# A change to a kernel

A Trainium2 kernel in raw Bass. Each change is traced through the code before it is run; then its result is given, and at the end why.

## The inputs

From the reference program:

~~~python
D_MODEL = 1024
BATCH = 1
SEQ = 512
DEPTH = 1
D_MIX = D_MODEL
SB_HEADS = 8
SB_HEAD_DIM = 64
SB_WIDTH = SB_HEADS * SB_HEAD_DIM
RW_HEADS = 8
RW_HEAD_DIM = 64
RW_WIDTH = RW_HEADS * RW_HEAD_DIM
LORA_W = 64
LORA_A = 64
LORA_G = 128
RW_IN = 3 * RW_WIDTH + LORA_W + LORA_A + LORA_G
SB_IN = 3 * SB_WIDTH
N_IN = SB_IN + RW_IN
Q_BLOCK = 128
N_GROUPS = 4
EXPERTS_PER_GROUP = 8
N_EXPERTS = N_GROUPS * EXPERTS_PER_GROUP
TOP_K_IN_GROUP = 2
D_EXPERT = 256
RMS_EPS = 1e-6
GN_EPS = 64e-5
HEAD_DIM = 64
A_Q_HEADS = 8
A_KV_HEADS = 2
A_WINDOW = 128
B_GROUPS = ((128, 1), (512, 4), (2048, 16))
B_HEADS_PER_GROUP = 8
A_WIDTH = A_Q_HEADS * HEAD_DIM
B_WIDTH = B_HEADS_PER_GROUP * HEAD_DIM
N_BRANCHES = 2
N_BUCKETS = 32
MAX_DISTANCE = 1024
REL_HEADS = A_Q_HEADS + len(B_GROUPS) * B_HEADS_PER_GROUP
IN_WIDTH = sum(PROJ_SIZES)
EPS = 1e-6
NEG_INF = -1e30
_drawn_inputs = setup_inputs
def setup_inputs(seed=0):
    out = dict(first_inputs(seed))
    for name, value in second_inputs(seed + 1).items():
        if name != "x":
            out[name + "_2"] = value
    return out
def setup_inputs(seed=0):
    import zlib
    import numpy as np
    out = dict(_drawn_inputs(seed))
    spreads = {}
    factors = {'sb_out_g': 3.172,
     'rw_w2': 4.104,
     'rw_a0': 3.041,
     'rw_k_k': 3.72,
     'rw_k_a': 4.116,
     'rw_ln_w': 3.579,
     'rw_ln_b': 4.055,
     'router_grp_b': 6.473,
     'router_exp_b': 5.078,
     'final_norm_g': 2.838,
     'norm_gain_2': 8.0,
     'q_norm_a_2': 8.0,
     'k_norm_a_2': 8.0,
     'q_norm_b_2': 8.0,
     'k_norm_b_2': 8.0,
     'sink_a_2': 8.0,
     'b_merge_2': 8.0}
    for name, (base, spread) in spreads.items():
        noise = np.random.default_rng([zlib.crc32(name.encode()), seed]).standard_normal(out[name].shape)
        drawn = base * np.exp(spread * noise) if base else spread * noise
        out[name] = jnp.asarray(drawn.astype(out[name].dtype))
    for name, factor in factors.items():
        out[name] = (out[name] * factor).astype(out[name].dtype)
    return out
~~~

## The kernel

This version passes the check below. Parts that the changes do not touch are left out, as marked.

~~~python
from contextlib import ExitStack
import numpy as np
import concourse.bass as bass
from concourse import mybir
F32 = mybir.dt.float32
F32R = mybir.dt.float32r
I32 = mybir.dt.int32
ALU = mybir.AluOpType
ACT = mybir.ActivationFunctionType
AX_X = mybir.AxisListType.X
P = 128
S = 512
# ... lines 13 to 18 left out
FT = HW // P
# ... lines 20 to 27 left out
CH = 64
NC = S // CH
LEVELS = 6
# ... lines 31 to 33 left out
DE = 256
# ... lines 35 to 67 left out
    def sem(self, name):
        self.own.append(self.nc.alloc_semaphore(name))
        return self.own[-1]
# ... lines 71 to 76 left out
def make_masks(pool, made, const):
# ... lines 78 to 95 left out
    for l in range(LEVELS):
        m = 1 << l
        lv = wide[:, l, :]
# ... lines 99 to 107 left out
        step(pool.tensor_copy(const["level"][b:b + CH, :, :], wide[b:b + CH, :, b:b + CH]))
        step(pool.tensor_copy(const["chunk_causal"][b:b + CH, :, :], cm[b:b + CH, :, b:b + CH]))
        step(pool.tensor_copy(const["eye"][b:b + CH, :], const["ident"][b:b + CH, b:b + CH]))
class Setup:
    def __init__(self, s, A, const, bank):
        self.A, self.const, self.bank = A, const, bank
# ... lines 114 to 129 left out
        const, ident = self.const, self.const["ident"]
# ... lines 131 to 153 left out
        const, par = self.const, self.const["par"]
# ... lines 155 to 162 left out
class Features:
    def __init__(self, s, tag, src, scale, gain, dst, const, banks, diag):
        self.src, self.scale, self.gain, self.dst, self.const, self.banks = src, scale, gain, dst, const, banks
# ... lines 166 to 185 left out
    def low(self, dve, k):
        dve.wait_ge(self.high_st, k + 1)
        dve.scalar_tensor_tensor(out=self.dst[1][:, k, :], in0=self.banks[k % len(self.banks)][:, :], scalar=self.gain_col(k),
                                 in1=self.dst[0][:, k, :], op0=ALU.mult, op1=ALU.subtract).then_inc(self.low_st, 1)
UNIT = 256
# ... lines 191 to 194 left out
class EarlyFeatures:
    def __init__(self, s, A, const, um, tmp, banks, H, made):
        self.made = made
        self.A, self.const, self.um, self.tmp, self.banks, self.H = A, const, um, tmp, banks, H
# ... lines 199 to 210 left out
    def make_starts(self, pool):
        pool.memset(self.starts[:, :], 1.0).then_inc(self.started, 1)
        pool.wait_ge(self.started, 1)
        pool.memset(self.starts[:, 0:S:CH], 0.0).then_inc(self.started, 1)
# ... lines 215 to 342 left out
            def _(sp):
                sp.wait_ge(setup.padded, 1)
                setup.load(sp, 0, 8)
                wts.load(sp, 0)
                setup.load(sp, 8, len(PARAM_ROWS))
                wts.load(sp, 1)
                for i in range(2, NU):
                    wts.load(sp, i)
                    if i == 3:
                        early.load(sp)
# ... lines 353 to 400 left out
            def _(pool):
                setup.make(pool)
                make_masks(pool, masks_made, const)
                early.make_starts(pool)
# ... lines 405 to 500 left out
class SplitWeights:
# ... lines 502 to 506 left out
        self.tag, self.part = tag, None
# ... lines 508 to 512 left out
        self.part = [[p[:, i] for i in range(2)] for p in both]
# ... lines 514 to 520 left out
    def split_high(self, act, n):
# ... lines 522 to 529 left out
        act.activation(self.part[0][n % 2], self.slot(n), ACT.Copy).then_inc(self.high, 1)
    def split_low(self, dve, n):
# ... lines 532 to 536 left out
        dve.tensor_tensor(self.part[1][n % 2], self.slot(n), self.part[0][n % 2],
                          ALU.subtract).then_inc(self.low, 1)
# ... lines 539 to 544 left out
def stick_breaking(nc, const, qk, v, raw, um, R, H):
# ... lines 546 to 548 left out
    with Scope(nc) as s:
# ... lines 550 to 578 left out
        with nc.Block() as block:
            @block.tensor
            def _(pe):
# ... lines 582 to 620 left out
                for f in range(FT):
                    if f >= 2:
                        pe.wait_ge(bonus_st, f - 1)
                    pe.matmul(avt[f % 2][:, :], const["heads"][:, :], R["bonus"][:, f, :], start=True, stop=True).then_inc(bz, 1)
# ... lines 625 to 639 left out
            def _(dve):
                def softplus(h):
                    dve.wait_ge(l_ready, h + 1)
                    if h >= 2:
                        dve.wait_ge(suf_ready, 3 * (h - 1))
                    dve.scalar_tensor_tensor(out=spl[:, h % 2, :], in0=zt[h % 2][:, 0:N], scalar=0.0, in1=ln[:, h % 2, :],
                                             op0=ALU.max, op1=ALU.add).then_inc(sp_ready, 1)
                def mask(h):
                    z, neg = zt[h % 2], const["neg_causal"][:, :]
                    last = z[:, S:S + 2 * 3 * P].rearrange("p (a n) -> p a n", a=2)[:, :, 0:P]
                    for n, (d, m) in enumerate(((z[:, 2 * S:2 * S + P], neg), (last, twice(neg)), (z[:, 0:P], neg))):
                        dve.wait_ge(suf_ready, 3 * h + n + 1)
                        dve.tensor_tensor(d, d, m, ALU.add).then_inc(neg_ready, 1)
                dve.tensor_tensor(R["bh"][:, :, :], R["bh"][:, :, :], H["cum"], ALU.mult).then_inc(steps, 1)
                for f in range(FT):
                    dve.wait_ge(bz, f + 1)
                    dve.tensor_tensor(R["bonus"][:, f, :], avt[f % 2][:, :], vT[:, f, :], ALU.mult).then_inc(bonus_st, 1)
                mid = R["mid"].rearrange("p (f c) -> p f c", c=NC)
                dve.tensor_tensor(R["step"], mid[:, :, 0:NC - 1], mid[:, :, 1:NC], ALU.mult).then_inc(steps, 1)
                softplus(0)
                for h in range(NH):
                    mask(h)
                    if h + 1 < NH:
                        softplus(h + 1)
                norm.scale(dve, 0)
                norm.scale(dve, 1)
            @block.gpsimd
            def _(pool):
                for h in range(NH):
                    pool.wait_ge(sp_ready, h + 1)
                    sp, a = spl[:, h % 2, :], acc[:, h % 2, :]
                    for d in diagonals(sp):
                        pool.tensor_tensor(d, d, twice(const["causal"][:, 0, :]), ALU.mult).then_inc(masked, 1)
                    pool.wait_ge(masked, 2 * (h + 1))
                    pool.tensor_tensor(a[:, 0:P], blk(sp, 2, 3), blk(sp, 3), ALU.add).then_inc(summed, 1)
                    pool.tensor_tensor(a[:, P:2 * P], blk(sp, 1, 2, 3), blk(sp, 2, 2, 3), ALU.add).then_inc(summed, 1)
                    pool.wait_ge(summed, 3 * h + 1)
                    pool.tensor_tensor(a[:, 2 * P:3 * P], blk(sp, 1, 3), a[:, 0:P], ALU.add).then_inc(summed, 1)
# ... lines 678 to 718 left out
        self.const, self.x, self.first = const, x, tiles[0]
# ... lines 720 to 739 left out
        dve.scalar_tensor_tensor(out=self.x[:, f, :], in0=self.x[:, f, :], scalar=par_col(self.const, PARAM_AT["sb_out_g"] + f),
                                 in1=self.rs[:, i, :], op0=ALU.mult, op1=ALU.mult).then_inc(self.scaled, 1)
def rwkv_chunks(nc, A, const, um, R, scratch, heads):
    G = 2 * TT
    vT = um[:, 2 * FT:3 * FT, :]
    with Scope(nc) as s:
# ... lines 746 to 753 stand in the diff
        sc_bank = l_bank
        kk_st = s.sem("kk_tokens_stored")
        tok_ready, tok_st = s.sem("tokens_turned"), s.sem("tokens_stored")
        sc_ready, sc_st = s.sem("scores_ready"), s.sem("scores_stored")
        bv_ready, bv_st = s.sem("bv_ready"), s.sem("bv_stored")
        u_ready, u_st = s.sems("u_ready", 2), s.sems("u_stored", 2)
        xu_ready, ux_ready = s.sems("xu_ready", 2), s.sems("ux_ready", 2)
        x_st, xt_st = s.sems("x_stored", 2), s.sems("xt_stored", 2)
        gh_ready, gh_st = s.sem("gh_ready"), s.sem("gh_stored")
        qo_ready, mn_ready = s.sem("q_o_ready"), s.sem("m_n_ready")
        q_st, o_st, m_st, n_st = s.sem("q_stored"), s.sem("o_stored"), s.sem("m_stored"), s.sem("n_stored")
        norm = HeadNorm(s, const, heads, (2, 3))
# ... lines 766 to 771 stand in the diff
            return row.rearrange("p (c h t) -> p c h t", h=2, t=CH)[:, :, h, :]
        with nc.Block() as block:
            @block.sync
            def _(sp):
                sp.dma_start(R["g2"], A["rw_g2"][0]).then_inc(g2_in, 16)
                sp.wait_ge(g2_in, 16)
            @block.tensor
            def _(pe):
                def scores(f):
# ... lines 781 to 784 left out
                    for r in range(2):
                        if f % 2:
                            pe.wait_ge(sc_st, 4 * (f - 1) + 2 * r + 2)
                        for p in (2 * r, 2 * r + 1):
                            for j, src in enumerate((R["bh"], R["kh"])):
                                for h, hs in halves:
                                    for odd in range(2):
                                        at = (p % 2) * 4 * CH + j * 2 * CH
                                        m = pe.matmul(sc_bank[r][odd][hs, at:at + 2 * CH], src[head(odd), f, p * P + h * CH:p * P + (h + 1) * CH],
                                                      R["kr"][head(odd), :, TT * f + p, hs], start=True, stop=True)
                        m.then_inc(sc_ready, 1)
                def turn_tokens(f):
                    for p in range(TT):
# ... lines 798 to 804 left out
                        for j, src in enumerate((R["kr"][:, 0, i, :], vT[:, f, ps], R["bh"][:, f, ps], R["kh"][:, f, ps])):
                            m = pe.transpose(f_bank[p % 2][:, j * P:(j + 1) * P], src, ident)
                        m.then_inc(tok_ready, 1)
                def key_values(f):
# ... lines 809 to 814 left out
                    if f >= 2:
                        pe.wait_ge(bv_st, f - 1)
                        pe.wait_ge(m_st, 2 * (f - q))
                        pe.wait_ge(n_st, f - q)
                    for g in range(G):
                        for h, hs in halves:
# ... lines 821 to 847 stand in the diff
                    pe.wait_ge(xt_st[q], LEVELS * (f // 2 + 1))
                    pe.wait_ge(bv_st, f + 1)
                    for r in range(2):
                        for g in range(4 * r, 4 * r + 4):
                            for h, hs in halves:
                                m = pe.matmul(bank[r][hs, (g % 4) * P:(g % 4 + 1) * P], xt[hs, q, g, :], tok[hs, q, g // 2, KK:BV + 1, head(g)],
                                              start=True, stop=True)
                        m.then_inc(gh_ready, 1)
                def outputs(f):
                    q = f % 2
                    bank = f_bank if q else l_bank[0]
                    pe.wait_ge(gh_st, 2 * f + 2)
                    for g in range(G):
                        p, at = g // 2, (g // 2) * 2 * CH
                        for h, hs in halves:
                            qo = bank[h][head(g), at:at + 2 * CH]
                            pe.matmul(qo[:, 0:CH], gh[hs, q, g, 0, :], sc[hs, q, g, 1, :], start=True, stop=True)
                            pe.matmul(qo[:, CH:2 * CH], gh[hs, q, g, 1, :], sc[hs, q, g, 1, :], start=True, stop=False)
                            m = pe.matmul(qo[:, CH:2 * CH], tok[hs, q, p, V, head(g)], sc[hs, q, g, 3, :], start=False, stop=True)
                    m.then_inc(qo_ready, 1)
                def states(f):
# ... lines 869 to 872 left out
                    for g in range(G):
                        p, at = g // 2, (g // 2) * 2 * HD
                        for h, hs in halves:
                            mn = s_bank[h][head(g), at:at + 2 * HD]
                            pe.matmul(mn[:, 0:HD], gh[hs, q, g, 0, :], tok[hs, q, p, B, head(g)], start=True, stop=True)
                            pe.matmul(mn[:, HD:2 * HD], tok[hs, q, p, B, head(g)], gh[hs, q, g, 1, :], start=True, stop=False)
                            m = pe.matmul(mn[:, HD:2 * HD], tok[hs, q, p, K, head(g)], tok[hs, q, p, V, head(g)], start=False, stop=True)
# ... lines 880 to 886 left out
                for i in range(FT // 2):
# ... lines 888 to 894 left out
                    states(f)
                    outputs(f + 1)
                    if more:
                        scores(f + 2)
                    states(f + 1)
                    if more:
# ... lines 901 to 906 stand in the diff
                    for p in range(TT):
                        i = TT * f + p
                        act.wait_ge(tok_ready, i + 1)
                        if f >= 2:
                            act.wait_ge(mn_ready, f - 1)
                        bank = f_bank[p % 2][:, :].rearrange("p (j n) -> p j n", j=4)
# ... lines 913 to 917 left out
                def store_corrections(f):
                    bank = l_bank[1] if f % 2 else f_bank
                    for r in range(2):
                        act.wait_ge(gh_ready, 2 * f + r + 1)
                        act.activation(gh[:, f % 2, 4 * r:4 * r + 4, :, :].rearrange("p g k n -> p (g k n)"), bank[r][:, :], ACT.Copy,
                                       scale=-1.0).then_inc(gh_st, 1)
                def store_outputs(f):
                    bank = f_bank if f % 2 else l_bank[0]
                    for h, hs in halves:
                        act.wait_ge(q_st, 2 * f + h + 1)
                        act.activation(by_half(R["o"][:, f, :], h), bank[h][:, :].rearrange("p (c k t) -> p c k t", c=TT, k=2)[:, :, 1, :],
                                       ACT.Copy).then_inc(o_st, 1)
                def store_states(f):
                    for h, hs in halves:
                        act.wait_ge(m_st, 2 * f + h + 1)
                        for p in range(TT):
                            c, at = 2 * p + h, p * 2 * HD + HD
                            ins = act.activation(R["mn"][:, NC * f + c, 1, :], s_bank[h][:, at:at + HD], ACT.Copy,
                                                 scale=R["step"][:, f, c:c + 1] if c < NC - 1 else 1.0)
# ... lines 937 to 958 left out
            def _(dve):
                def mask_scores(f):
                    mask = const["chunk_causal"][:, :, :].rearrange("p k t -> p (k t)").unsqueeze(1).to_broadcast([P, 2, 4 * CH])
                    for r in range(2):
                        dve.wait_ge(sc_ready, 2 * f + r + 1)
                        if f >= 2:
                            dve.wait_ge(mn_ready, f - 1)
                        for odd in range(2):
                            g = 4 * r + odd
                            dve.tensor_tensor(sc[:, f % 2, g:g + 3:2, :, :].rearrange("p g k t -> p g (k t)"),
                                              sc_bank[r][odd][:, :].rearrange("p (g x) -> p g x", g=2), mask, ALU.mult).then_inc(sc_st, 1)
# ... lines 970 to 993 stand in the diff
                    for h, hs in halves:
                        dve.tensor_tensor(by_half(R["q"][:, f, :], h), bank[h][:, :].rearrange("p (c k t) -> p c k t", c=TT, k=2)[:, :, 0, :],
                                          R["kr"][:, 1, TT * f:TT * (f + 1), hs], ALU.add).then_inc(q_st, 1)
                def finish_states(f):
                    dve.wait_ge(mn_ready, f + 1)
                    for h, hs in halves:
                        dve.tensor_tensor(R["mn"][:, NC * f + h:NC * (f + 1):2, 0, :],
                                          s_bank[h][:, :].rearrange("p (c k n) -> p c k n", c=TT, k=2)[:, :, 0, :],
                                          eye[:, :].unsqueeze(1).to_broadcast([P, TT, HD]), ALU.add).then_inc(m_st, 1)
# ... lines 1003 to 1017 left out
def rwkv_output(nc, const, um, R, mixT, next_w):
    with Scope(nc) as s:
# ... lines 1020 to 1033 left out
        mn = R["mn"][:, :, :, :].rearrange("p (f c) k n -> p f c k n", c=NC)
        def state(c, f):
            return mn[:, f, 0, 1, :] if c == 1 else st[:, c, f, :]
        with nc.Block() as block:
            @block.sync
            def _(sp):
                for n in range(2):
                    next_w.load(sp, n)
            @block.tensor
            def _(pe):
                for c in range(1, NC - 1):
                    for f in range(FT):
                        if c > 1:
                            pe.wait_ge(zs, FT * (c - 2) + f + 1)
                        for b in (0, HD):
                            m = pe.matmul(z_bank[f][b:b + HD, 0:HD], R["mn"][b:b + HD, f * NC + c, 0, :],
                                          state(c, f)[b:b + HD, :], start=True, stop=True)
                        m.then_inc(step_ready, 1)
                    if c <= FT:
                        if c > 2:
                            pe.wait_ge(gate_st, c - 2)
                        pe.matmul(g_bank[(c - 1) % 2][:, :], R["g2"][:, (c - 1) * P:c * P], um[:, 3 * FT + 1, :],
                                  start=True, stop=True).then_inc(gate_ready, 1)
                pe.wait_ge(zs, FT * (NC - 2))
                for j in range(FT + 2):
                    if j < FT:
                        if j >= 2:
                            pe.wait_ge(o_st, j - 1)
                        for c in range(1, NC):
                            for b in (0, HD):
                                m = pe.matmul(o_bank[j % 2][b:b + HD, c * CH:(c + 1) * CH], state(c, j)[b:b + HD, :],
                                              R["q"][b:b + HD, j, c * CH:(c + 1) * CH], start=True, stop=True)
                        m.then_inc(o_ready, 1)
                    if 0 <= j - 1 < FT:
# ... lines 1068 to 1071 left out
                        pe.matmul(m_bank[i % 2][:, :], const["heads"][:, :], R["o"][:, i, :], start=True, stop=True).then_inc(mean, 1)
# ... lines 1073 to 1079 left out
            def _(dve):
                for c in range(1, NC - 1):
                    for f in range(FT):
                        dve.wait_ge(step_ready, FT * (c - 1) + f + 1)
                        dve.scalar_tensor_tensor(out=state(c + 1, f), in0=z_bank[f][:, 0:HD], scalar=R["step"][:, f, c:c + 1],
                                                 in1=mn[:, f, c, 1, :], op0=ALU.mult, op1=ALU.add).then_inc(zs, 1)
                w, bcol = PARAM_AT["rw_ln_w"], PARAM_AT["rw_ln_b"]
                for j in range(FT + 2):
                    if j < FT:
                        dve.wait_ge(o_ready, j + 1)
                        o = R["o"][:, j, CH:S]
                        dve.tensor_tensor(o, o_bank[j % 2][:, CH:S], o, ALU.add).then_inc(o_st, 1)
                    if 0 <= j - 1 < FT:
# ... lines 1093 to 1097 left out
                        dve.scalar_tensor_tensor(out=xc[:, i % 2, :], in0=m_bank[i % 2][:, :], scalar=-1.0 / HD,
                                                 in1=R["o"][:, i, :], op0=ALU.mult, op1=ALU.add).then_inc(cent, 1)
                    if 0 <= j - 2 < FT:
# ... lines 1101 to 1107 left out
                        dve.scalar_tensor_tensor(out=y, in0=y, scalar=par_col(const, bcol + i), in1=R["bonus"][:, i, :],
# ... lines 1109 to 1111 left out
                        dve.tensor_tensor(mixT[:, FT + i, :], y, R["gate"][:, i, :], ALU.mult).then_inc(fin, 1)
            @block.scalar
            def _(act):
                act.preload_act_table_set("natural_log_exp_and_others")
                for f in range(FT):
                    act.wait_ge(gate_ready, f + 1)
                    act.activation(R["gate"][:, f, :], g_bank[f % 2][:, :], ACT.Copy).then_inc(gate_st, 1)
                for i in range(FT):
                    act.wait_ge(cent, i + 1)
                    if i >= 2:
                        act.wait_ge(var, i - 1)
                    act.activation(sq[:, i % 2, :], xc[:, i % 2, :], ACT.Square).then_inc(sqd, 1)
                    act.wait_ge(var, i + 1)
                    if i >= 2:
                        act.wait_ge(fin, 3 * (i - 2) + 1)
                    act.activation(rs[:, i % 2, :], v_bank[i % 2][:, :], ACT.Ln, scale=1.0 / HD, bias=const["gn_eps"][:, :]).then_inc(lg, 1)
                    act.wait_ge(lg, i + 1)
                    act.activation(rs[:, i % 2, :], rs[:, i % 2, :], ACT.Exp, scale=-0.5).then_inc(rstd, 1)
def out_projection(nc, const, wts, xT, h, tag, out=None, early=None):
    NU = len(wts.cols)
    with Scope(nc) as s:
# ... lines 1133 to 1143 left out
        with nc.Block() as block:
# ... lines 1145 to 1204 left out
            def _(act):
                for k in range(KC):
                    act.activation(x[0][k], xT[:, k, :], ACT.Copy).then_inc(x_high, 1)
                    if k == 0:
                        wts.split_high(act, 0)
                wts.split_high(act, 1)
                if head:
                    act.preload_act_table(ACT.Sqrt)
                for u in range(NU):
                    wts.split_high(act, u + 2)
                    if head:
                        for k in (2 * u, 2 * u + 1):
                            head.store(act, k)
                        head.square(act, u, added)
                if head:
                    head.scale(act)
            @block.gpsimd
            def _(pool):
                if head:
                    head.constants(pool)
                    pool.wait_ge(x_low, KC)
                    head.lists.first_gather(pool)
            @block.vector
            def _(dve):
                for k in range(KC):
                    dve.wait_ge(x_high, k + 1)
                    dve.tensor_tensor(x[1][k], xT[:, k, :], x[0][k], ALU.subtract).then_inc(x_low, 1)
                    if k == 0:
                        wts.split_low(dve, 0)
                for u in range(NU):
                    wts.split_low(dve, u + 1)
                    for c in range(TT):
                        dve.wait_ge(ready, TT * u + c + 1)
                        dst = h[:, c, u * UNIT:(u + 1) * UNIT]
                        dve.tensor_tensor(dst, banks[(TT * u + c) % nb][:, 0:UNIT], dst, ALU.add).then_inc(added, 1)
                if head:
                    head.finish(dve)
                    head.choose(dve)
class Router:
    MADE = 8
    def __init__(self, s, A, M, const, h, room, spare):
        self.A, self.M, self.const, self.h = A, M, const, h
# ... lines 1247 to 1254 left out
        self.part = s.sb("ffn_ss_part", [P, TT, D // UNIT])
# ... lines 1256 to 1269 left out
        self.t_bank, self.l_bank = s.ps("router_in_ps"), s.ps("logit_ps")
# ... lines 1271 to 1304 left out
    def score(self, pe, k):
# ... lines 1306 to 1308 left out
        pe.matmul(self.l_bank[0:NL, :], self.w[:, k, :], self.hT[:, k % 2, :], start=(k == 0), stop=(k == KC - 1)).then_inc(self.scored, 1)
    def square(self, act, u, added):
        for c in range(TT):
# ... lines 1312 to 1315 left out
            act.activation(self.sq[:, :], self.h[:, c, u * UNIT:(u + 1) * UNIT], ACT.Square, accum_out=self.part[:, c, u:u + 1]).then_inc(self.squared, 1)
# ... lines 1317 to 1346 left out
    def finish(self, dve):
        rs, lg, rstd = self.rs, self.lg, self.rstd
        dve.wait_ge(self.squared, TT * (D // UNIT))
        dve.tensor_reduce(self.ss[:, :], self.part[:, :, :], AX_X, ALU.add).then_inc(rstd, 1)
# ... lines 1351 to 1355 left out
        dve.tensor_copy(self.lt, self.l_bank[0:NL, :]).then_inc(self.lt_st, 1)
        dve.wait_ge(rstd, 4)
        dve.wait_ge(self.back, 1)
        dve.tensor_tensor(lg[:, :, :], self.t_bank[:, 0:TT * NL].rearrange("p (c n) -> p c n", c=TT),
                          rs[:, :].unsqueeze(2).to_broadcast([P, TT, NL]), ALU.mult).then_inc(self.lg_st, 1)
        dve.wait_ge(self.lg_st, 1)
        dve.tensor_tensor(lg[:, :, :], lg[:, :, :], self.b[:, :].unsqueeze(1).to_broadcast([P, TT, NL]), ALU.add).then_inc(self.lg_st, 1)
        dve.wait_ge(self.lg_st, 2)
    def choose(self, dve):
# ... lines 1365 to 1390 left out
        dve.tensor_tensor(self.t4[:, :, :], lg[:, :, 0:NG], wide(self.gm[:, :], NG), ALU.subtract).then_inc(self.less, 1)
        dve.tensor_tensor(M["second_exp"][:, :], top[1][:, :], top[0][:, :], ALU.subtract).then_inc(self.less, 1)
# ... lines 1393 to 1406 left out
class Lists:
    def __init__(self, s, M):
# ... lines 1409 to 1414 left out
        self.zeroed, self.offs_made, self.x_in = s.sem("gathered_zeroed"), s.sem("offsets_made"), s.sems("tokens_gathered", GB)
    def mark(self, dve, n, at):
        pl = self.M["places"][:, :, :].rearrange("p j c -> p (j c)")
        dve.tensor_tensor(at, pl.unsqueeze(2).to_broadcast([P, 2 * TT, CAP]),
                          self.M["place_row"][:, :].unsqueeze(1).to_broadcast([P, 2 * TT, CAP]), ALU.is_equal).then_inc(self.marked, 1)
# ... lines 1420 to 1439 left out
    def first_gather(self, pool):
        pool.iota(self.offs[:, :, :], [[S, 2], [0, NE]], base=S, channel_multiplier=0, allow_small_or_imprecise_dtypes=True).then_inc(self.offs_made, 1)
        for j in range(GB):
            pool.memset(self.xg[j][:, :], 0.0).then_inc(self.zeroed, 1)
        pool.wait_ge(self.zeroed, GB)
# ... lines 1445 to 1454 left out
def experts(nc, A, const, h, xn_dram, y_dram, M):
    with Scope(nc) as s:
# ... lines 1457 to 1492 left out
        with nc.Block() as block:
            @block.sync
            def _(sp):
                last = rounds(sp)
                with sp.Fori(0, last) as rnd:
                    for e in range(NE - NB + 1):
                        if e < NE - NB:
                            sp.wait_ge(gu, rnd * NE + e + 1)
                            load_matrix(sp, A, M, "gate", e % NB, e + NB)
                            load_matrix(sp, A, M, "up", e % NB, e + NB)
                        if e:
                            sp.wait_ge(y_r, rnd * NE + e)
                            load_matrix(sp, A, M, "down", (e - 1) % NB, e - 1 + NB)
                    sp.wait_ge(y_r, rnd * NE + NE)
                    sp.sem_inc(seen_sp)
                    with sp.If(rnd + 1 < last):
                        for j in range(NB):
                            load_expert(sp, A, M, j, j)
                sp.dma_start(M["second_w"], second_columns(A)[0][:, :, second_columns(A)[1][0]:second_columns(A)[1][0] + UNIT]).then_inc(const["second_w_in"], 16)
                sp.dma_start(fin_g, A["final_norm_g"].rearrange("(a d) -> a d", a=1).broadcast_to([P, D])).then_inc(gain_in, 16)
                sp.wait_ge(places_free, last + 1)
                for c in range(TT):
                    sp.dma_start(yg[c], rows[:, c, :, :]).then_inc(got[c], 16)
# ... lines 1516 to 1627 left out
            def _(dve):
# ... lines 1629 to 1635 left out
                def store_tokens(rnd, e):
                    dve.wait_ge(turned, rnd * NE + e + 1)
                    dve.tensor_tensor(xT[e % 2][:, :, :], t_bank[e % 2][:, :].rearrange("p (k c) -> p k c", k=KC),
                                      M["gain"][:, :].unsqueeze(2).to_broadcast([P, KC, CAP]), ALU.mult).then_inc(t_st, 1)
# ... lines 1640 to 1699 left out
BUCKETS = 32
SKEW = 16
COL = {"qa": 0, "ka": 512, "va": 640, "qb": 768, "kb": 2304, "vb": 3840, "ga": 5376, "gb": 5888, "mg": 6400}
class BiasRows:
    def __init__(self, s, A, const, room, bank):
        self.A, self.const, self.bank = A, const, bank
# ... lines 1706 to 1750 left out
def project_second(nc, A, const, hT, T, wts):
# ... lines 1752 to 1754 left out
    for u in range(len(wts.cols)):
# ... lines 1756 to 1766 left out
        else:
            g, half = divmod((col - COL["vb"]) // UNIT, 2)
# ... lines 1769 to 1777 left out
    with Scope(nc) as s:
        sq, rs = (T["scratch"][:, i * 2 * S:(i + 1) * 2 * S].rearrange("p (b t) -> p b t", b=2) for i in range(2))
        sq_part = [s.sb(f"qk_sq_{n}", [P, b, S], F32R) for n, b in (("high", 2), ("low", 1))]
        bank = [s.ps(f"proj_ps{i}") for i in range(NBANK)]
# ... lines 1782 to 1790 left out
        with nc.Block() as block:
            @block.sync
            def _(sp):
                rows = T["v_dram"].rearrange("(c p) w -> p c w", p=P)
                early = 2 * HW // UNIT
                bias.load(sp)
                for u in range(1, len(wts.cols)):
                    wts.load(sp, u)
                    if u == 2:
                        bias.store(sp)
                    if 3 <= u < early + 3:
                        cols = slice((u - 3) * UNIT, (u - 2) * UNIT)
                        sp.wait_ge(v_st, plain.index(last_job[u - 3]) + 1)
                        sp.dma_start(rows[:, :, cols], T["v12"][:, :, cols]).then_inc(T["v12_written"], 16)
                    if u == early + 4:
                        sp.wait_ge(T["v12_written"], 16 * early)
                        sp.wait_ge(bias.stored, 64)
                        load_bias(sp, const, T["band0"], 0, 0, 3 * P, T["band0_in"])
                sp.wait_ge(v_st, len(plain))
                for half in range(2):
                    to, frm = slice(half * CH, (half + 1) * CH), slice((1 - half) * CH, (2 - half) * CH)
                    sp.dma_start(T["v0"][to, 0, :], T["v0_plain"][to, half * (TT - 1), :]).then_inc(T["v0_in"], 16)
                    sp.dma_start(T["v0"][to, 1:TT, :], T["v0_plain"][frm, half:half + TT - 1, :]).then_inc(T["v0_in"], 16)
# ... lines 1814 to 1896 left out
            def _(pool):
                for i in range(len(normed)):
                    pool.wait_ge(sq_high, i + 1)
                    if i:
                        pool.wait_ge(summed, i)
                    pool.tensor_tensor(sq_part[1][:, 0, :], sq[:, i % 2, :], sq_part[0][:, i % 2, :], ALU.subtract).then_inc(sq_low, 1)
# ... lines 1903 to 1935 left out
def windowed_attention(nc, const, T, next_w):
# ... lines 1937 to 1940 left out
    with Scope(nc) as s:
# ... lines 1942 to 1975 left out
        def part(g, i, q, h, what):
# ... lines 1977 to 1980 left out
        with nc.Block() as block:
            @block.sync
            def _(sp):
                load_bias(sp, const, T["band1"], 1, CH, 2 * P, tiled[0])
                for k in range(2):
                    load_bias(sp, const, T["classes"][:, :, k * P:(k + 1) * P], 2 + k, 0, P, tiled[1 + k])
                sp.wait_ge(biased, HU * units.index((1, 0, 0)))
                sp.dma_start(T["v12"][:, :, :], T["v_dram"].rearrange("(t c) w -> t c w", c=CLS)).then_inc(v12_in, 16)
                sp.wait_ge(used, HU * units.index((2, 0, 0)))
                next_w.load(sp, 0)
                for c in range(CLS):
                    sp.wait_ge(o_st, units.index((2, c, 1)) + 1)
                    sp.dma_start(T["part_dram"].rearrange("(t c) w -> c t w", c=CLS)[c], T["y12"][:, c, :]).then_inc(class_out, 16)
                sp.wait_ge(class_out, 16 * CLS)
            @block.vector
            def _(dve):
# ... lines 1997 to 2000 left out
                def bias(u, h):
# ... lines 2002 to 2019 left out
                    dve.tensor_tensor_reduce(out=sc[:, u % 2, h, 0:w], in0=s_bank[n % 4][:, 0:w], in1=tile, scale=-1.0,
                                             scalar=nsink[:, head:head + 1] if g == 0 else -3.0 * NEG, op0=ALU.add, op1=ALU.min,
                                             accum_out=part(g, i, q, h, 0)).then_inc(biased, 1)
# ... lines 2023 to 2025 left out
                def finish(u):
# ... lines 2027 to 2030 left out
                    if g == 0:
# ... lines 2032 to 2034 left out
                        dve.tensor_tensor(T["ya"][:, i, HU * HD * q:HU * HD * (q + 1)].rearrange("p (h d) -> p h d", h=HU),
                                          o.rearrange("p (h d) -> p h d", h=HU),
                                          inv[:, u % 2, :].unsqueeze(2).to_broadcast([P, HU, HD]), ALU.mult).then_inc(o_st, 1)
# ... lines 2038 to 2125 left out
            def _(act):
                act.preload_act_table_set("natural_log_exp_and_others")
                for u in range(NU):
                    g, i, q = units[u]
                    w = width(u)
                    for h in range(HU):
                        act.wait_ge(biased, HU * u + h + 1)
                        act.activation(sc[:, u % 2, h, 0:w], sc[:, u % 2, h, 0:w], ACT.Exp, scale=-1.0, bias=part(g, i, q, h, 0),
                                       accum_out=part(g, i, q, h, 1)).then_inc(p_ready, 1)
                    if 2 <= u < 2 + TT:
                        act.activation(const["h"][:, u - 2, :], const["h"][:, u - 2, :], ACT.Copy, scale=const["fin_rstd"][:, u - 2:u - 1])
                    if g == 0:
                        act.wait_ge(less, u + 1)
                        act.activation(ex[:, u, :], ex[:, u, :], ACT.Exp).then_inc(sunk, 1)
# ... lines 2140 to 2189 left out
def gate_and_merge(nc, A, const, hT, T, merged, wts, next_w):
# ... lines 2191 to 2194 left out
    with Scope(nc) as s:
# ... lines 2196 to 2205 left out
        bank = [s.ps(f"gate_ps{i}") for i in range(NBANK)]
# ... lines 2207 to 2210 left out
        turned, t_st, ready, sig_r, gated, part = (
            s.sem("gm_" + n) for n in ("turned", "branch_gated", "ready", "sigmoid", "gate_ready", "part"))
        y = [T["ya"], T["y0"]]
        with nc.Block() as block:
            @block.sync
            def _(sp):
                for n in range(NU):
                    if n:
                        wts.load(sp, n)
                    if n == 0:
                        groups.load(sp)
                    if n >= NU - 2:
                        sp.wait_ge(turned, 2 * FT)
                        next_w.load(sp, n - (NU - 2))
                    if n < 2:
                        sp.dma_start(bw[n][:, :, :], (wa, wb)[n]).then_inc(b_in, 16)
            @block.tensor
            def _(pe):
# ... lines 2229 to 2249 left out
                for j in range(4):
                    for half in range(2):
                        for b in range(2):
# ... lines 2253 to 2258 left out
                            else:
                                k, r = divmod(o - 2 * NGU, 4)
                                pe.wait_ge(sig_r, 2 * NGU + 2 * k + r + 1) if r < 2 else pe.wait_ge(part, 3 * k + r - 1)
# ... lines 2262 to 2266 left out
                        for b in range(2):
# ... lines 2268 to 2270 left out
                            else:
                                k, r = divmod(o - 2 * NGU, 4)
                                pe.wait_ge(sig_r, 2 * NGU + 2 * k + r + 1) if r < 2 else pe.wait_ge(part, 3 * k + r - 1)
# ... lines 2274 to 2280 left out
            def _(act):
                wts.split_high(act, 0)
                for f in range(2 * NGU):
                    if f % 2 == 0:
                        wts.split_high(act, f // 2 + 1)
                    if f == 2 * NGU - 2:
                        groups.exps(act)
                    act.wait_ge(ready, f + 1)
                    if f >= 3:
                        act.wait_ge(gated, f - 2)
                    act.activation(sg[:, f % 3, :], bank[f % NBANK][:, :], ACT.Sigmoid).then_inc(sig_r, 1)
                wts.split_high(act, NGU + 1)
                for t in range(KC):
                    for b in range(2):
                        i = 2 * NGU + 2 * t + b
                        n = 2 * NGU + 4 * t + b
                        act.wait_ge(ready, n + 1)
                        o = i - 3
                        if o < 2 * NGU:
                            act.wait_ge(gated, o + 1)
                        else:
                            k, r = divmod(o - 2 * NGU, 2)
                            act.wait_ge(part, 3 * k + r + 1)
                        act.activation(sg[:, i % 3, :], bank[n % NBANK][:, :], ACT.Sigmoid,
                                       bias=par_col(const, PARAM_AT["b_merge_2"] + b * KC + t)).then_inc(sig_r, 1)
                        if t % 2:
                            wts.split_high(act, NGU + t + 1 + b)
            @block.vector
            def _(dve):
# ... lines 2310 to 2322 left out
                for t in range(KC):
# ... lines 2324 to 2326 left out
                    for b in range(2):
# ... lines 2328 to 2331 left out
                        if b == 0 and t:
                            dve.wait_ge(part, 3 * t)
                        dve.tensor_tensor(mix[:, b, :], bank[n % NBANK][:, :], sg[:, i % 3, :], ALU.mult).then_inc(part, 1)
                    dve.wait_ge(part, 3 * t + 2)
                    dve.tensor_tensor(merged[:, t, :], mix[:, 0, :], mix[:, 1, :], ALU.add).then_inc(part, 1)
# ... lines 2337 to 2374 left out
def program(nc, A, out):
    Scope.ended = []
    with Scope(nc) as g:
        const = {"h": g.sb("h", [P, TT, D]), "ident": g.sb("ident", [P, P]), "par": g.sb("params", [P, N_PARAMS]),
                 "heads": g.sb("heads", [P, P]), "heads_exact": g.sb("heads_exact", [P, P], F32R),
                 "head_gains": g.sb("head_gains", [P, 4]), "sink": g.sb("sink", [P, NH]),
                 "bias_dram": nc.dram_tensor("bias_rows_dram", (4, NH, SKEW, 512), F32, kind="Internal").ap(),
                 "factors": g.sb("token_factors", [P, 2, TT]),
                 "second_w_in": g.sem("second_w_loaded"),
# ... lines 2384 to 2390 left out
        M = {"gate": [], "up": [], "down": [], "places": once.sb("places", [P, 2, TT]), "marks": once.sb("place_marks", [P, 2 * TT, 2, NE]),
             "place_row": once.sb("place_row", [P, CAP]), "gain": once.sb("ffn_gain", [P, KC]),
             "group_exp": once.sb("group_exp", [P, TT, NG]), "second_exp": once.sb("second_exp", [P, TT]),
             "weights": once.sb("route_weights", [P, 2, TT]), "rounds": once.sb("rounds", [P, 1], I32),
             "xn_dram": nc.dram_tensor("ffn_in_dram", (S, D), F32, kind="Internal").ap(),
             "xn_in": g.sem("ffn_in_stored"), "gain_in": g.sem("ffn_gain_loaded"), "exps": g.sem("route_exps")}
        y_dram = nc.dram_tensor("expert_rows_dram", (2 * S, D), F32, kind="Internal").ap()
        keys = g.sb_right("slot_scratch_and_keys", [P, 3 * KC * DE])
        part = [keys[:, i * KC * DE:(i + 1) * KC * DE] for i in range(3)]
        M["second_w"] = part[0].rearrange("p (k n) -> p k n", k=KC)
        with Scope(nc) as moe:
# ... lines 2402 to 2412 left out
            with Scope(nc) as b1:
# ... lines 2414 to 2416 left out
                scratch = keys[:, 0:2 * KC * DE]
                raw = scratch.rearrange("p (a k n) -> p a k n", a=2, k=KC)
                with Scope(nc) as mid:
                    const.update({"level": mid.sb("level", [P, LEVELS, CH]),
                                  "chunk_causal": mid.sb("chunk_causal", [P, 4, CH]), "eye": mid.sb("eye", [P, CH])})
# ... lines 2422 to 2425 left out
                    R = {"gate": part[2].rearrange("p (f t) -> p f t", f=FT), "bonus": um[:, 0:FT, :], "kr": kr, "bh": b_hat,
# ... lines 2427 to 2445 left out
                            solve = ch.sb("chunk_solve", [P, 2 * KC * DE])
# ... lines 2447 to 2462 left out
def shape_constants():
    def bucket(rel):
        half, exact = BUCKETS // 2, BUCKETS // 4
# ... lines 2466 to 2490 left out
~~~

## The check

Each version is built for the chip and then run in the instruction-level simulator with its race detector on. The run must end, and the outputs must be finite and agree with the reference within bounds. A version can fail by a data race, a semaphore race, a deadlock, NaN or inf, wrong values, a read of memory that it has not written, or a refusal by the build. The simulator fills memory that was never written with NaN and refuses most reads of bytes that still belong to an earlier tile.

## Change 1, to the kernel above

~~~diff
--- before.py
+++ after.py
@@ -746,8 +746,10 @@
         tok = s.sb("token_side", [P, 2, TT, 5, P])
         KK, BV, V, B, K = range(5)
         sc = s.sb("chunk_scores", [P, 2, G, 4, CH])
-        xt, x, u = (scratch[:, i * 2 * G * CH:(i + 1) * 2 * G * CH].rearrange("p (q g t) -> p q g t", q=2, g=G) for i in range(3))
-        gh = scratch[:, 4 * G * CH:8 * G * CH].rearrange("p (q g k n) -> p q g k n", q=2, g=G, k=2)
+        xt, x, u0, u1 = (scratch[:, i * 2 * G * CH:(i + 1) * 2 * G * CH].rearrange("p (q g t) -> p q g t", q=2, g=G) for i in range(4))
+        u = (u0, u1)
+        gh = R["gate"].rearrange("p f t -> p (f t)").rearrange("p (q g k n) -> p q g k n", q=2, g=G, k=2)
+        zeroed = s.sem("solver_columns_zeroed")
         s_bank = [s.ps(f"score_ps{i}") for i in range(2)]
         l_bank = [[s.ps(f"level_ps{q}{i}") for i in range(2)] for q in range(2)]
         f_bank = [s.ps(f"final_ps{i}") for i in range(2)]
@@ -766,6 +768,16 @@
         g2_in = s.sem("lora_g_loaded")
         ident, eye = const["ident"][:, :], const["eye"]
         halves = ((0, slice(0, CH)), (1, slice(CH, P)))
+        def half(t, l, h):
+            return t.rearrange("p (b h x) -> p b h x", h=2, x=1 << l)[:, :, h, :]
+        def halves_of(t, l, h):
+            return t.rearrange("p g (b h x) -> p g b h x", h=2, x=1 << l)[:, :, :, h, :]
+        def packed(bank, l):
+            return bank[:, 0:G * CH // 2].rearrange("p (g b x) -> p g b x", g=G, x=1 << l)
+        def stale(t, old, new):
+            if new > old:
+                return t.rearrange("p q g (a n b o c) -> p (q g a) n b o c", n=2, b=1 << new - old - 1, o=2, c=1 << old)[:, :, 1, :, 0, :]
+            return t.rearrange("p q g (a o b n c) -> p (q g a) o b n c", o=2, b=1 << old - new - 1, n=2, c=1 << new)[:, :, 0, :, 1, :]
         def head(g):
             return slice(HD * (g % 2), HD * (g % 2 + 1))
         def by_half(row, h):
@@ -821,27 +833,33 @@
                             m = pe.matmul(s_bank[q][hs, g * HD:(g + 1) * HD], sc[hs, q, g, 2, :], tok[hs, q, g // 2, V, head(g)],
                                           start=True, stop=True)
                     m.then_inc(bv_ready, 1)
-                def products(out, lhs, rhs):
+                def products(out, lhs, rhs, w=CH // 2):
                     for g in range(G):
                         for h, hs in halves:
-                            m = pe.matmul(out[hs, g * CH:(g + 1) * CH], lhs(hs, g), rhs(hs, g), start=True, stop=True)
+                            m = pe.matmul(out[hs, g * w:(g + 1) * w], lhs(hs, g), rhs(hs, g), start=True, stop=True)
                     return m
                 def levels(i):
                     pe.wait_ge(sc_st, 8 * (i + 1))
                     for l in range(LEVELS):
+                        n = LEVELS * i + l
                         for q in range(2):
                             if l:
                                 pe.wait_ge(x_st[q], (LEVELS - 1) * i + l)
                             products(l_bank[q][0], lambda hs, g: sc[hs, q, g, 0, :],
-                                     lambda hs, g: x[hs, q, g, :] if l else eye[hs, :]).then_inc(u_ready[q], 1)
+                                     lambda hs, g: half(x[hs, q, g, :] if l else eye[hs, :], l, 0)).then_inc(u_ready[q], 1)
+                        pe.wait_ge(zeroed, n + 1)
                         for q in range(2):
-                            pe.wait_ge(u_st[q], LEVELS * i + l + 1)
+                            pe.wait_ge(u_st[q], n + 1)
                             if l:
-                                pe.wait_ge(xt_st[q], LEVELS * i + l)
+                                pe.wait_ge(xt_st[q], n)
                             if 0 < l < LEVELS - 1:
-                                products(l_bank[q][0], lambda hs, g: xt[hs, q, g, :], lambda hs, g: u[hs, q, g, :]).then_inc(xu_ready[q], 1)
-                            products(l_bank[q][1], lambda hs, g: u[hs, q, g, :],
-                                     lambda hs, g: xt[hs, q, g, :] if l else eye[hs, :]).then_inc(ux_ready[q], 1)
+                                products(l_bank[q][0], lambda hs, g: xt[hs, q, g, :],
+                                         lambda hs, g: half(u[l % 2][hs, q, g, :], l, 0)).then_inc(xu_ready[q], 1)
+                            if l:
+                                products(l_bank[q][1], lambda hs, g: u[l % 2][hs, q, g, :],
+                                         lambda hs, g: half(xt[hs, q, g, :], l, 1)).then_inc(ux_ready[q], 1)
+                            else:
+                                products(l_bank[q][1], lambda hs, g: u[0][hs, q, g, :], lambda hs, g: eye[hs, :], CH).then_inc(ux_ready[q], 1)
                 def corrections(f):
                     q = f % 2
                     bank = l_bank[1] if q else f_bank
@@ -901,6 +919,17 @@
                         scores(f + 3)
                         turn_tokens(f + 2)
                         turn_tokens(f + 3)
+            @block.gpsimd
+            def _(pool):
+                for p in range(2):
+                    pool.memset(u[p], 0.0).then_inc(zeroed, 1)
+                for n in range(2, LEVELS * (FT // 2)):
+                    old, new = (n - 2) % LEVELS, n % LEVELS
+                    for q in range(2):
+                        pool.wait_ge(ux_ready[q], n - 1)
+                        if old == 0:
+                            pool.wait_ge(x_st[q], (LEVELS - 1) * (n // LEVELS) + 1)
+                    pool.memset(stale(u[new % 2], old, new), 0.0).then_inc(zeroed, 1)
             @block.scalar
             def _(act):
                 def store_tokens(f):
@@ -970,24 +999,34 @@
                 def solve(i):
                     ids = eye[:, :].unsqueeze(1).to_broadcast([P, G, CH])
                     for l in range(LEVELS):
-                        lv = const["level"][:, l, :].unsqueeze(1).to_broadcast([P, G, CH])
+                        n = LEVELS * i + l
+                        size = [P, G, CH >> l + 1, 1 << l]
+                        lv = half(const["level"][:, l, :], l, 0).unsqueeze(1).to_broadcast(size)
+                        if n < 2:
+                            dve.wait_ge(zeroed, n + 1)
                         for q in range(2):
-                            dve.wait_ge(u_ready[q], LEVELS * i + l + 1)
-                            if l:
-                                dve.wait_ge(ux_ready[q], LEVELS * i + l)
-                            elif i:
+                            dve.wait_ge(u_ready[q], n + 1)
+                            if n >= 2:
+                                dve.wait_ge(ux_ready[q], n - 1)
+                            if l == 0 and i:
                                 dve.wait_ge(mn_ready, 2 * i)
-                            dve.tensor_tensor(u[:, q, :, :], l_bank[q][0][:, :].rearrange("p (g t) -> p g t", g=G), lv, ALU.mult).then_inc(u_st[q], 1)
+                            dve.tensor_tensor(halves_of(u[l % 2][:, q, :, :], l, 0), packed(l_bank[q][0], l), lv, ALU.mult).then_inc(u_st[q], 1)
                         for q in range(2):
-                            bank = [l_bank[q][j][:, :].rearrange("p (g t) -> p g t", g=G) for j in range(2)]
                             if l == 0:
-                                dve.wait_ge(u_st[q], LEVELS * i + 1)
-                                dve.tensor_tensor(x[:, q, :, :], ids, u[:, q, :, :], ALU.subtract).then_inc(x_st[q], 1)
+                                dve.wait_ge(u_st[q], n + 1)
+                                dve.wait_ge(zeroed, n + 1)
+                                dve.tensor_tensor(x[:, q, :, :], ids, u[0][:, q, :, :], ALU.subtract).then_inc(x_st[q], 1)
                             elif l < LEVELS - 1:
                                 dve.wait_ge(xu_ready[q], (LEVELS - 2) * i + l)
-                                dve.tensor_tensor(x[:, q, :, :], x[:, q, :, :], bank[0], ALU.subtract).then_inc(x_st[q], 1)
-                            dve.wait_ge(ux_ready[q], LEVELS * i + l + 1)
-                            dve.tensor_tensor(xt[:, q, :, :], xt[:, q, :, :] if l else ids, bank[1], ALU.subtract).then_inc(xt_st[q], 1)
+                                part = halves_of(x[:, q, :, :], l, 0)
+                                dve.tensor_tensor(part, part, packed(l_bank[q][0], l), ALU.subtract).then_inc(x_st[q], 1)
+                            dve.wait_ge(ux_ready[q], n + 1)
+                            if l:
+                                part = halves_of(xt[:, q, :, :], l, 1)
+                                dve.tensor_tensor(part, part, packed(l_bank[q][1], l), ALU.subtract).then_inc(xt_st[q], 1)
+                            else:
+                                dve.tensor_tensor(xt[:, q, :, :], ids, l_bank[q][1][:, :].rearrange("p (g t) -> p g t", g=G),
+                                                  ALU.subtract).then_inc(xt_st[q], 1)
                 def finish_outputs(f):
                     bank = f_bank if f % 2 else l_bank[0]
                     dve.wait_ge(qo_ready, f + 1)
~~~

### Trace

1. The hunks in order.
- Hunk 1: `xt, x, u0, u1` become four 1024-column slices of `scratch`. `gh` moves to `R["gate"]`. Semaphore `zeroed` is new.
- Hunk 2: the view helpers `half`, `halves_of`, `packed` and `stale`.
- Hunk 3 (PE): `products` takes a width `w`. The level products cover only half of the columns, in `l_bank[q][0]` and `l_bank[q][1]`. A wait on `zeroed` is added, and `u` alternates by `l % 2`.
- Hunk 4: a new gpsimd program that clears `u` and later its stale columns.
- Hunk 5 (DVE): `solve` works on half columns. The ux_ready wait changes from `LEVELS * i + l` to `n - 1`, with waits on `zeroed` added.

2. Sizes. G = 8, CH = 64 and G*CH = 512, so the slices are xt 0:1024, x 1024:2048, u0 2048:3072, u1 3072:4096. The visible candidates for `scratch` both have 2*KC*DE = 4096 columns, so they fit. `gh` needs 2*8*2*64 = 2048 columns. `R["gate"]` is `part[2]`, KC*DE = 2048 columns as 4 by 512, so it fits exactly. The old `gh` at 2048:4096 overlapped the old `u`; that overlap is gone.

3. Does anything else hold `part[2]` during this block? The printed use of `R["gate"]` is the `act.activation(R["gate"][:, f, :], ...)` in `rwkv_output`, a later block that overwrites all four rows after `gh` is dead. Other uses of `part[2]` would stand in lines that are left out. No printed line shows a live one.

4. Does taking only half of the columns keep the algebra? `scores` puts source tokens (`bh`) on partitions and query tokens on columns, and the causal mask keeps source before query. With `sc` stationary the product is sc.T @ x, and sc.T is lower triangular. At level l the wanted block has rows in half 1 and columns in half 0, so U's columns lie in half 0. X U keeps those columns, matching `half(u, l, 0)` and the update of `x` half 0. U.T @ xt has columns in half 1, matching `half(xt, l, 1)` and the update of `xt` half 1. At l = 0, `xt` takes the full 64 columns from `eye`, with `w = CH`, and DVE reads the full bank. The selection holds.

5. Views. For l = 0, `half` gives [64, 32, 1]; for l = 5, [64, 1, 32]; both are 32 elements into 32 output columns. `corrections` already feeds a [64, 2, 64] moving operand into 128 columns. `packed` reads columns 0:256, exactly what 8 products of 32 wrote. `size` is [P, 8, CH >> (l+1), 1 << l], since `+` binds tighter than `>>`: 32 by 1 at l = 0, 4 by 8 at l = 3, 1 by 32 at l = 5. That is three free dimensions. The Trainium skill's DVE scalar-operand page gives the tensor_tensor layout as three 3-D patterns; its SBUF page counts partitions separately, as active channels. The operands therefore fit, and each DVE instruction has one PSUM input.

6. Are the columns outside the written half zero when PE uses all of U? Level `old` writes the columns whose bit `old` is 0. Two levels later, level `new` overwrites those with bit `new` 0. What stays stale has bit `old` 0 and bit `new` 1. For new > old the split is `(a n b o c)` with n = 1, o = 0; n = 2 has old 0, new 2, c = 1, b = 2, a = 8, product 64. For n = 6, old is 4 and new 0: `(a o b n c)` with c = 1, b = 8, a = 2, o = 0, n = 1. For n = 7, old 5 and new 1: c = 2, b = 8, a = 1. For the last, n = 11, old is 3 and new 5. Each selects exactly the stale set. Merging `(q g a)` is regular, since q steps 512 and g steps 64. The two initial full memsets start the invariant, and six levels keep parity equal to `l % 2`.

7. Does pool clear too early? At n it waits `ux_ready[q] >= n - 1` for both q, meaning level n-2's last PE read of that buffer is done; its XU product is earlier in PE order. The PSUM and TensorE pages of the Trainium skill say matmuls complete in program order. The DVE reader `ids - u[0]` is the other reader of level 0. For old = 0, n = 2 waits x_st 1 and n = 8 waits x_st 5*1+1 = 6, exactly that subtract. At n = 2, `ux_ready >= 1` follows `zeroed >= 1`, so the two memsets of u0 are ordered.

8. Pool and DVE may write one U buffer at once at level n. DVE touches bit n's half 0 and pool only half 1, so the bytes are disjoint. Could interleaving be mistaken for a race? `store_states` writes `mn[..., 1, :]` while `finish_states` may be writing `mn[..., 0, :]` for the other h, interleaved the same way. The Trainium skill does not describe the detector, but no byte is shared. For n = 0 and 1 pool clears the whole buffer, and `if n < 2: dve.wait_ge(zeroed, n + 1)` orders DVE after it.

9. Readers of the cleared columns. PE waits `zeroed, n + 1` before either U product. DVE's full read at l = 0 waits both `u_st` and `zeroed`. For n = 6 that is 7, and pool has made 2 + 5 = 7 increments by then. Only pool increments `zeroed`, so no other increment can meet a wait.

10. DVE overwrites of U. For n >= 2 it waits `ux_ready >= n - 1`, PE's last read of that buffer. Loosening from n to n - 1 matches two buffers. For x: PE's read at level l precedes `xu_ready`, value 4*i + l, with levels 1 to 4 counted. For xt: `ux_ready >= n + 1` covers both PE reads. The in-place reads of earlier DVE results are ordered through PE: `x_st` at 5*i + l before the A X product, `xt_st` at n before the U products.

11. PSUM. `l_bank[q][0]` receives A X; DVE reads it; XU overwrites after `u_st >= n + 1`; the next A X waits `x_st`. At l = 5 that is 5*i + 5, the level 4 update. `l_bank[q][1]` is rewritten after `xt_st >= n`. At i = 1, l = 0 the score banks are drained, since PE waits `sc_st >= 16`. No bank is written while DVE reads it.

12. Reuse at i = 1. DVE at n = 6 waits `mn_ready >= 2`, after `states(1)` and, in PE order, `outputs(1)`. `corrections(2)` needs `xt_st` 12, so `gh` slot 0 is rewritten after its readers. `xt` at level 6 is protected by the same wait. Pool at n = 6 runs earlier but touches only `u0`, which `gh` no longer shares.

13. Deadlock: pool n depends on PE level n-2 and DVE's first x of a round; PE level n depends on pool n and DVE's U of level n; DVE's U depends on PE's A X. At n = 8 pool needs x_st 6, produced at n = 6. No cycle appears. Pool ends at n = 11, and its waits reach only ux_ready 10.

14. Weighing: no certain fault is found. The riskiest access is pool's stale clear beside DVE's write and PE's full read of U. It closes through `pe.wait_ge(zeroed, n + 1)`, `pool.wait_ge(ux_ready[q], n - 1)` and the disjoint halves. The residue is the unseen use of `part[2]` and of the upper scratch before the block. The forecast is a pass.

Verdict before the run: it passes the check (chance of passing: 86 in 100).

### Result

The version passed the check. It also gave the right result on a Trainium2 chip.

## Why change 1 passed

A near version failed with a data race:

~~~text
RaceCondition: Single-core race (core 0)
WRITE(chunk_solve) without proper synchronization with prior op READ(chunk_solve) which is DVE instruction #128, but this WRITE is only synchronized with DVE instructions through #127.
Prior Instruction I-3999 : DVE TensorTensor wait:S[solver_columns_zeroed]>=1 out=[dt.float32@chunk_solve_set+1024:[[4096, 128], [1, 512]]] in=[dt.float32@eye_set:[[64, 128], [0, 8], [1, 64]], dt.float32@chunk_solve_set+2048:[[4096, 128], [1, 512]]] op=AluOpType.subtract  update:S[x_stored0]++1
[cut]
~~~

From that version to this one:

~~~diff
--- before.py
+++ after.py
@@ -928,4 +928,6 @@
                     for q in range(2):
                         pool.wait_ge(ux_ready[q], n - 1)
+                        if old == 0:
+                            pool.wait_ge(x_st[q], (LEVELS - 1) * (n // LEVELS) + 1)
                     pool.memset(stale(u[new % 2], old, new), 0.0).then_inc(zeroed, 1)
             @block.scalar
~~~

The easiest place to break was the clearing of stale columns in `u0`. At level 0 that buffer has two kinds of reader: PE's products, counted by `ux_ready`, and DVE's `dve.tensor_tensor(x[:, q, :, :], ids, u[0][:, q, :, :], ALU.subtract).then_inc(x_st[q], 1)`. The wait `pool.wait_ge(ux_ready[q], n - 1)` covers PE only: PE's U products wait for `u_st`, `zeroed` and, past level 0, `xt_st`, so at level 0 `ux_ready` can rise before the subtract has finished reading. The lines `if old == 0:` and `pool.wait_ge(x_st[q], (LEVELS - 1) * (n // LEVELS) + 1)` order the memset after that subtract: 1 at n = 2, 6 at n = 8.

The near version differs by those two lines alone. Its message names the prior op as a DVE subtract reading `chunk_solve` at offset 2048, which is `u0` for q = 0, writing offset 1024 (`x`) and updating `x_stored0`. That is the level 0 subtract. The writer is cut from the message, but the two added lines only delay the pool memset and the run then passes, so the writer is that memset at n = 2, synchronized with DVE through #127 but not #128. The rule, a write must be ordered after every earlier reader, comes from the message.

The trace in hindsight. The forecast was right, and step 7 decided it: it named the DVE reader `ids - u[0]` and closed it with the x_st values 1 and 6, which recount correctly. Two sentences are loose without touching the verdict. Step 5 says each DVE instruction has one PSUM input, but the level 0 subtract `ids, u[0]` has none. Step 3 names one printed use of `R["gate"]`, but `rwkv_output` also reads it in the product into `mixT`. The pass settles step 8's doubt for the simulator: DVE and pool writing interleaved, disjoint columns of one buffer was not reported. It also settles the doubts about the `part[2]` and scratch lines left out, on which steps 2, 3 and 14 rested, as far as the check can see. The chip run gave the right result too. Step 14 ranked pool's clear beside DVE's write and PE's read highest and quoted only the `ux_ready` and `zeroed` waits; the near failure shows the `x_st` wait closing step 7 was equally needed.

To carry over. When a clear of a reused buffer moves to another engine, list every reader of the old contents by engine and find a wait that covers each; a semaphore from one reader, here PE's `ux_ready` at level 0, does not cover a second reader on DVE that PE has not waited for.
